# A change to a kernel

A Trainium2 kernel in raw Bass. Each change is traced through the code before it is run; then its result is given, and at the end why.

## The inputs

From the reference program:

~~~python
D_MODEL = 1024
BATCH = 1
SEQ = 256
DEPTH = 1
GRID_W = 64
CTX_LEN = 256
ATT_HEADS = 16
ATT_KV_HEADS = 4
ATT_HEAD_DIM = 64
ATT_GROUP = ATT_HEADS // ATT_KV_HEADS
WINDOW = 128
ATT_BLOCK = 128
ROPE_BASE = 10000.0
ATT_SCALE = ATT_HEAD_DIM ** -0.5
ML_HEADS = 4
ML_QK_DIM = 128
ML_V_DIM = 256
ML_CHUNK = 128
D_FF = 2816
CONV_W = 3
EPS = 1e-6
NEG_INF = -1e30
ATT_Q_W = ATT_HEADS * ATT_HEAD_DIM
ATT_KV_W = ATT_KV_HEADS * ATT_HEAD_DIM
ML_QK_W = ML_HEADS * ML_QK_DIM
ML_V_W = ML_HEADS * ML_V_DIM
ML_GATE_W = 2 * 2 * ML_HEADS
IN_SPLITS = (ATT_Q_W, ATT_KV_W, ATT_KV_W, ML_QK_W, ML_QK_W, ML_V_W, ML_V_W, ML_GATE_W, D_MODEL, D_MODEL)
IN_W = ATT_Q_W + 2 * ATT_KV_W + 2 * ML_QK_W + 2 * ML_V_W + ML_GATE_W + 2 * D_MODEL
DEPTH_2 = 2
HEAD_DIM = 64
H_FOX = 8
H_SB = 8
N_HEADS = H_FOX + H_SB
MIX_WIDTH = N_HEADS * HEAD_DIM
ATTN_IN = 3 * MIX_WIDTH + H_FOX
CONV_WIDTH = D_MODEL
CONV_K = 3
FFN_CONV_K = 3
Q_BLOCK = 128
N_ATTN = (DEPTH_2 + 1) // 2
def setup_inputs(seed=0):
    out = dict(first_inputs(seed))
    for name, value in second_inputs(seed + 1).items():
        if name != "x":
            out[name + "_2"] = value
    return out
def setup_inputs(seed=0):
    import zlib
    import numpy as np
    out = dict(_drawn_inputs(seed))
    spreads = {}
    factors = {'norm1_w': 8.0,
     'q_norm_w': 8.0,
     'k_norm_w': 8.0,
     'attn_sink': 8.0,
     'ml_norm_w': 25.28,
     'norm2_w': 7.335,
     'conv_b': 7.72,
     'attn_norm_2': 2.929,
     'fox_q_gain_2': 23.746,
     'fox_k_gain_2': 8.0,
     'sb_q_gain_2': 39.201,
     'sb_k_gain_2': 35.077,
     'conv_norm_2': 8.0,
     'ffn_norm_2': 8.0}
    for name, (base, spread) in spreads.items():
        noise = np.random.default_rng([zlib.crc32(name.encode()), seed]).standard_normal(out[name].shape)
        drawn = base * np.exp(spread * noise) if base else spread * noise
        out[name] = jnp.asarray(drawn.astype(out[name].dtype))
    for name, factor in factors.items():
        out[name] = (out[name] * factor).astype(out[name].dtype)
    return out
~~~

## The kernel

This version passes the check below. Parts that the changes do not touch are left out, as marked.

~~~python
import concourse.bass as bass
from concourse import mybir
from contextlib import ExitStack
import numpy as np
P = 128
D = 1024
KC = D // P
T = 256
HD = 64
FF = 2816
NF = FF // P
RING = 6
NEG = -1e30
EPS = 1e-6
W_IN_JOBS = (["mk"] * 4 + ["mq"] * 4 + ["mv"] * 4 + ["ak"] * 2 + ["mv"] * 4 + ["av"] * 2 + ["aq"] * 8 + ["mo"] * 8
# ... lines 16 to 24 left out
MOD_FIRST = 2 * KC
GM0 = W_IN_JOBS.index("gm")
STREAM = [("mod", n) for n in range(MOD_FIRST)] + [("w", s) for s in range(GM0)]
# ... lines 28 to 47 left out
C_IDENT, C_ONES, C_MASKA, C_SELQ = 0, 128, 256, 384
C_KEEP = 512
# ... lines 50 to 62 left out
A_KT, A_QT, A_V, A_AK, A_AV, A_AQ, A_MO, A_WORK = 0, 2048, 3072, 7168, 8192, 9216, 11264, 13312
A_END = A_WORK + 3584
GATE_P = 100
def build(nc, xc_d, crow_d, params_d, const_d, const1_d, const2_d, wgate_d, wf_d, stream_d, out_d):
# ... lines 67 to 69 left out
    with ctx:
# ... lines 71 to 77 left out
        X = sb("X", [P, KC, 2 * T])
        Hh = sb("Hh", [P, KC, 2 * T], f32r)
        Hl = sb("Hl", [P, KC, 2 * T], f32r)
# ... lines 81 to 83 left out
        K0 = sb("k0", [P, C_KEEP])
        KX = sb("kx", [P, C1_N])
        PR = sb("params", [P, N_PARAMS])
# ... lines 87 to 90 left out
        ROWS = sb("rows", [P, 768])
        NG = sb("ng", [P, 2, T])
        PS = ctx.enter_context(nc.psum_tensor("ps", [P, 8, 512], f32))
        ident = K0[:, C_IDENT:C_IDENT + P]
        ones = K0[:, C_ONES:C_ONES + P]
        maskA = K0[:, C_MASKA:C_MASKA + P]
        def pr(name, a=0, b=None, rows=slice(None)):
            lo, hi = PC[name]
            return PR[rows, lo + a:(hi if b is None else lo + b)]
        def ar(at, n, rows=slice(None)):
            return AR[rows, at:at + n]
# ... lines 102 to 107 left out
        moT = ar(A_MO, 2048).rearrange("p (b t) -> p b t", b=8)
        gaT = ar(A_V, 2048).rearrange("p (b t) -> p b t", b=8)
        gmT = ar(A_V + 2048, 2048).rearrange("p (b t) -> p b t", b=8)
        attN = ar(A_KT, 2048).rearrange("p (q n) -> p q n", q=2)
        mlN = X[:, :, T:2 * T]
        sq = ar(A_V, 4096).rearrange("p (k t) -> p k t", k=KC)
        work = ar(A_WORK, 3584)
# ... lines 115 to 158 left out
        S = {n: sem(n) for n in (
            "silu_c", "mod_acc", "sq_ready", "y0_done", "hh_done", "wg_hi", "evac_a", "gate_act", "em_done", "qk_sq",
            "row_act", "ctx_exp", "lat_exp", "ml_sq", "ml_act", "att_exp", "sink_act", "sig_done", "t_hi",
            "down_hi", "centre", "silu_done", "f_act", "sb_l", "sb_w", "fox_exp", "t2_hi", "cu_c", "mix_t",
            "x_ready", "newton", "h32_done", "hl_done", "small", "mod_ready", "evac_v", "gate_add", "gate_lf",
            "rows_ready", "em_arg", "ut_ready", "row_v", "rq_done", "arg_done", "pmul_done", "comb_done",
# ... lines 165 to 174 left out
        def _(sp):
            def load(r, m=None):
                if r >= RING:
                    kind, n = STREAM[r - RING]
# ... lines 179 to 186 left out
                src = stream_d[r] if m is None else stream_d[bass.ds(r + RING * m, 1)].rearrange("a p n -> p (a n)")
                sp.dma_start(raw[:, r % RING, :], src).then_inc(raw_in[r % RING], 16)
# ... lines 189 to 206 left out
        def _(pool):
            pool.dma_start(crow, crow_d).then_inc(s_crow, 16)
            pool.dma_start(K0[:, :], const_d).then_inc(s_k0, 16)
            pool.dma_start(PR[:, :], params_d).then_inc(s_par, 16)
            pool.dma_start(KX[:, :], const1_d).then_inc(s_kx, 16)
            pool.dma_start(ar(A_KT, KC * GATE_P), wgate_d).then_inc(s_wg, 16)
            def rest(s, m=None):
                pool.wait_ge(hi_done, s + 1 if m is None else s + 1 + RING * m)
                slot, rslot = s % RING, RAW_OF_W[s] % RING
                pool.tensor_tensor(wlo[:, slot, :], raw[:, rslot, :], whi[:, slot, :].bitcast(f32),
                                   ALU.subtract).then_inc(rest_done[0], 1)
# ... lines 218 to 225 left out
            while s < S_END:
# ... lines 227 to 233 left out
                else:
                    if s == S_ATT2:
# ... lines 236 to 238 left out
                        pool.dma_start(ar(A_MO, KC * 8), wf_d).then_inc(s_wf, 16)
# ... lines 240 to 244 left out
        for q, kind in enumerate(W_IN_JOBS):
            if kind in ("mv", "av"):
                gp_bank.append(None)
                gp_before.append(None)
                if W_IN_JOBS[q + 1] != kind:
                    share = 2 if kind == "mv" else 1
                    _n = {"a": _n["a"] + share, "v": _n["v"] + share}
            else:
                gp_bank.append(len(_own) % 2)
                gp_before.append(_own[-2] if len(_own) >= 2 else None)
                _own.append(q)
                who = "v" if kind in ("ak", "aq") else "a"
                _n = {**_n, who: _n[who] + 1}
# ... lines 258 to 264 stand in the diff
        def splittable(q, made=MOD_FIRST):
            t = q
            while t + 1 < S_END and t < q + RING:
                if any(kind == "mod" and n >= made for kind, n in STREAM[:RAW_OF_W[t + 1] - RING + 1]):
# ... lines 269 to 271 left out
        def unit(u):
            b, half, qt = u // 4, (u // 2) % 2, u % 2
            return b, half, qt, 16 * qt + 2 * b + half
# ... lines 275 to 279 left out
        def p_lat(h):
            return work[:, 768 * (h % 2):768 * (h % 2) + 768]
        def p_ctx(h):
            return work[:, 1536 + 1024 * (h % 2):2560 + 1024 * (h % 2)].rearrange("p (d n) -> p d n", d=2)
# ... lines 284 to 289 stand in the diff
        gg = lf
        q2 = ar(0, 4096).rearrange("p (b t) -> p b t", b=16)
        v2 = ar(4096, 2048).rearrange("p (t n) -> p t n", t=2)
        o2 = ar(6144, 2048).rearrange("p (q n) -> p q n", q=2)
        sbL = [ar(8192 + 384 * i, 384) for i in range(2)]
        sbS = [ar(8960 + 384 * i, 384) for i in range(2)]
        sbB = [ar(9728 + 384 * i, 384) for i in range(2)]
        sbW = [ar(10496 + 384 * i, 384) for i in range(2)]
        wf_raw = ar(A_MO, KC * 8)
        wfh = sb("wfh", [P, KC, 8], f32r)
        wfl = sb("wfl", [P, KC, 8], f32r)
        sqr2 = [ar(11392 + 256 * i, 256) for i in range(2)]
        fr = [ar(11904 + 256 * i, 256) for i in range(5)]
# ... lines 303 to 308 stand in the diff
        def fin_bank(i):
            return (6 if i < 8 else 0) + i % 2
        FFP = {S_FFN1: ("cw0", 0), S_FFN2: ("cw1", 1), S_FFN3: ("cw2", 2)}
        @block.tensor
        def _(pe):
            def mm3(out, lh, ll, rh, rl, start, stop):
                pe.matmul(out, lh, rh, start=start, stop=False, skip_group_check=True)
                pe.matmul(out, lh, rl, start=False, stop=False, skip_group_check=True)
                return pe.matmul(out, ll, rh, start=False, stop=stop, skip_group_check=True)
            def w(s, k):
                return whi[:, s % RING, k * P:(k + 1) * P], wlo[:, s % RING, k * P:(k + 1) * P]
            def product_t(s, out, c0, n, norm=None):
                for k in range(KC):
                    if norm is not None:
                        pe.wait_ge(S["hl_done"], HU[norm] + (2 * k + 2 if norm == 0 else k + 1))
                    mm = mm3(out, *w(s, k), Hh[:, k, c0:c0 + n], Hl[:, k, c0:c0 + n], k == 0, k == KC - 1)
                mm.then_inc(blk_done, 1)
            def product_n(s, width, k0, at, norm=None):
                for c in range(D // width):
# ... lines 328 to 331 left out
                    for half in range(width // wide):
                        cols = slice(width * c + wide * half, width * c + wide * half + wide)
                        wh_, wl_ = whi[:, s % RING, cols], wlo[:, s % RING, cols]
                        for tt, (out, first) in at(half):
                            tok = slice(tt * P, tt * P + P)
                            pe.matmul(out, Hh[:, k, tok], wh_, start=k == 0 and first, stop=False,
                                      skip_group_check=True)
                            pe.matmul(out, Hl[:, k, tok], wh_, start=False, stop=False, skip_group_check=True)
                            mm = pe.matmul(out, Hh[:, k, tok], wl_, start=False, stop=k == KC - 1,
                                           skip_group_check=True)
                mm.then_inc(blk_done, 1)
            def product_k(s, rh, rl, first, last):
                for n in range(KC):
                    mm = mm3(PS[:, n // 2, (n % 2) * T:(n % 2) * T + T], *w(s, n), rh, rl,
                             first and n % 2 == 0, last)
                mm.then_inc(blk_done, 1)
            def sumsq(n):
                width, bank = (2 * T, 1) if n == 0 else (T, 4)
                for k in range(KC):
                    pe.wait_ge(S["sq_ready"], 8 * n + k + 1)
                    mm = pe.matmul(PS[:, bank, 0:width], ones, sq[:, k, 0:width], start=k == 0, stop=k == KC - 1)
                mm.then_inc(S["ss_ready"], 1)
# ... lines 354 to 360 left out
            for k in range(KC):
                pe.wait_ge(S["hl_done"], 2 * k + 2)
                mm = mm3(PS[0:GATE_P, 2, :], wgh[:, k, :], wgl[:, k, :], Hh[:, k, :], Hl[:, k, :],
                         k == 0, k == KC - 1)
            mm.then_inc(S["gates_ps"], 1)
            def gp_job(q):
                kind, bank = W_IN_JOBS[q], gp_bank[q]
                if gp_before[q] is not None:
                    before = gp_before[q]
                    if W_IN_JOBS[before] in ("ak", "aq"):
                        pe.wait_ge(S["evac_v"], gp_after[before]["v"])
                    else:
                        pe.wait_ge(S["evac_a"], gp_after[before]["a"])
                wait_rest(pe, q)
                if kind == "mv":
                    i = q - (MV_A - 3 if q <= MV_A else MV_B - 3)
                    if q == MV_A - 3:
                        pe.wait_ge(S["silu_c"], 4)
                    if q == MV_B - 3:
                        wait_evacuated(pe, MV_A)
                    product_n(q, 512, 2 * i, lambda half: [(tt, (PS[:, 4 + tt, :], True)) for tt in range(4)])
                elif kind == "av":
                    if q == AV:
                        pe.wait_ge(S["ut_ready"], 1)
                    product_n(q, 256, 4 * (q - AV), lambda half: [
                        (tt, (PS[:, 2 + tt // 2, T * (tt % 2):T * (tt % 2) + T], tt % 2 == 0)) for tt in range(4)])
                else:
                    n = 2 * T if kind in ("mk", "ak") else T
                    product_t(q, PS[:, bank, 0:n], 0, n)
            def key_query_sums(i):
                pe.wait_ge(S["qk_sq"], i + 1)
                if i < 2:
                    mm = pe.matmul(PS[0:4, 7, :], K0[:, C_SELQ + 16 * i:C_SELQ + 16 * i + 4], sqr[i % 2],
                                   start=i == 0, stop=i == 1)
                else:
                    b = i - 2
                    mm = pe.matmul(PS[0:16, 6, 0:T], K0[:, C_SELQ + 16 * b:C_SELQ + 16 * b + 16],
                                   sqr[i % 2][:, 0:T], start=b == 0, stop=b == 7)
                mm.then_inc(S["st_done"], 1)
            pe.wait_ge(s_kx, 16)
            for q in range(28):
                gp_job(q)
                if q == 10:
# ... lines 404 to 407 left out
                    for tt in range(2):
                        mm = pe.transpose(PS[:, 3, 144 + 36 * tt:180 + 36 * tt], NG[0:36, 1, P * tt:P * tt + P],
                                          ident[0:36, 0:36])
                    mm.then_inc(S["u_t"], 1)
# ... lines 412 to 417 left out
            def decay_rows(h):
# ... lines 419 to 423 left out
                for d in range(2):
                    r = 32 * d + h
                    mm = pe.matmul(PS[:, 4, T * d:T * d + T], ident[0:36, r:r + 1].broadcast_to((36, P)),
                                   NG[0:36, 0, :], start=True, stop=True)
                mm.then_inc(S["bc_done"], 1)
            def ml_scores(h):
                if h >= 1:
                    pe.wait_ge(S["pmul_done"], 6 * h)
                for st in range(4):
                    mm = pe.matmul(PS[:, 2 + st // 2, T * (st % 2):T * (st % 2) + T], kT[:, h, P * st:P * st + P],
                                   qT[:, h, :], start=True, stop=True)
                mm.then_inc(S["qk_done"], 1)
            def ml_values(h):
# ... lines 437 to 439 left out
                for d in range(2):
                    for tt in range(2):
# ... lines 442 to 447 left out
                        for i, (st, prob) in enumerate(parts):
                            a, z = i == 0, i == len(parts) - 1
                            pe.matmul(PS[:, 5 + d, T * tt:T * tt + T], prob, mV[:, st, T * h:T * h + T],
                                      start=a, stop=z)
                            mm = pe.matmul(PS[:, 7, 2 * d + tt:2 * d + tt + 1], prob, ones[:, 0:1], start=a, stop=z)
                mm.then_inc(S["pv_done"], 1)
            pe.wait_ge(S["rq_done"], 2)
            wait_evacuated(pe, MO - 1)
            for h in range(5):
                if h < 4:
                    decay_rows(h)
                    ml_scores(h)
                    gp_job(28 + 2 * h)
                if h >= 1:
                    ml_values(h - 1)
                if h < 4:
                    gp_job(29 + 2 * h)
            pe.wait_ge(S["comb_done"], 28)
            pe.wait_ge(S["c_kept"], 2)
# ... lines 467 to 472 stand in the diff
                else:
                    pe.wait_ge(S["spread_ready"], 1)
                if i < 2:
                    src, rows, sel, n = akT[:, i, :], ROWS[0:4, 256:768], spread[0:4, P * i:P * i + P], 2 * T
                else:
                    b = i - 2
                    src, rows, sel, n = aqT[:, b, :], ROWS[0:16, 0:256], spread[0:16, P * b:P * b + P], T
                pe.matmul(PS[:, 2 + i % 2, 0:T], KX[:, C1_ROT:C1_ROT + P], src[:, 0:T], start=True, stop=True)
# ... lines 481 to 487 stand in the diff
                    pe.wait_ge(S["qk_fin"], 10)
                else:
                    pe.wait_ge(S["att_exp"], u - 1)
                rows = slice(HD * half, HD * half + HD)
                bank = 2 + u % 2
                pe.matmul(PS[:, bank, :], aqT[rows, b, P * qt:P * qt + P], akT[rows, b // 4, :],
                          start=True, stop=False, skip_group_check=True)
                cols, mask = (slice(P, 2 * P), maskA) if qt == 0 else (slice(0, P), KX[:, C1_MASKB:C1_MASKB + P])
                pe.matmul(PS[:, bank, cols], ident, mask, start=False, stop=True,
                          skip_group_check=True).then_inc(S["sc_done"], 1)
            def att_transposes(u):
                pe.wait_ge(S["att_exp"], u + 1)
                if u >= 2:
                    pe.wait_ge(S["pt_done"], u - 1)
                for kt in range(4):
                    mm = pe.transpose(PS[:, 4 + u % 2, P * kt:P * kt + P], a_P[u % 3][:, P * kt:P * kt + P], ident)
                mm.then_inc(S["tr_done"], 1)
            def att_values(u):
                b, half, qt, _ = unit(u)
# ... lines 507 to 513 stand in the diff
                kv = 2 * (b // 4) + half
                for kt in range(4):
                    mm = pe.matmul(PS[:, 6 + g % 2, at:at + HD], a_PT[u % 2][:, P * kt:P * kt + P],
                                   avN[:, kt, HD * kv:HD * kv + HD], start=kt == 0, stop=kt == 3)
                mm.then_inc(S["av_done"], 1)
            for u in range(34):
                if u < 32:
                    att_scores(u)
                    if u % 4 == 0:
                        gp_job(GM0 + u // 4)
                if 1 <= u < 33:
                    att_transposes(u - 1)
# ... lines 526 to 545 stand in the diff
                wait_rest(pe, s)
                pe.wait_ge(S["down_lo"], i + 1)
                product_k(s, dh[:, i % 2, :], dl[:, i % 2, :], i == 0, i == KC - 1)
            pe.wait_ge(S["t_lo"], 2 * KC)
# ... lines 550 to 559 left out
            def ffn(f, norm):
                nf = FFN_STARTS.index(f)
# ... lines 562 to 612 left out
            for j in range(16):
# ... lines 614 to 617 left out
                if j == 1:
                    pe.wait_ge(S["wg_lo"], 2)
                    for k in range(KC):
                        mm = mm3(PS[0:8, 7, 0:T], wfh[:, k, :], wfl[:, k, :], Hh[:, k, 0:T], Hl[:, k, 0:T],
                                 k == 0, k == KC - 1)
                    mm.then_inc(S["gates2_ps"], 1)
# ... lines 624 to 630 left out
            def sb_scores(h):
                rows, b = half_of(h)
# ... lines 633 to 640 left out
            def sb_later(h):
# ... lines 642 to 644 left out
                bank = 4 + h % 2
                pe.matmul(PS[:, bank, 0:T], tri, sbS[h % 2][:, 0:T], start=True, stop=False, skip_group_check=True)
                pe.matmul(PS[:, bank, P:T], ones, sbS[h % 2][:, T:T + P], start=False, stop=True,
                          skip_group_check=True)
                pe.matmul(PS[:, bank, T:T + P], tri, sbS[h % 2][:, T:T + P], start=False, stop=True,
                          skip_group_check=True).then_inc(S["r_done"], 1)
            def sb_values(h):
                pe.wait_ge(S["sb_wm"], h + 1)
                v = slice(512 + HD * h, 512 + HD * h + HD)
                at = slice(HD * h, HD * h + HD)
                pe.matmul(PS[:, 6, at], sbW[h % 2][:, 0:P], v2[:, 0, v], start=True, stop=True)
                pe.matmul(PS[:, 7, at], sbW[h % 2][:, P:T], v2[:, 0, v], start=True, stop=False)
                pe.matmul(PS[:, 7, at], sbW[h % 2][:, T:T + P], v2[:, 1, v], start=False,
# ... lines 658 to 667 left out
                    sb_values(h - 2)
            def fox_scores(u):
                h, qt = u // 2, u % 2
                n = P * (qt + 1)
# ... lines 672 to 691 stand in the diff
                    pe.wait_ge(S["fox_pt"], u - 1)
                else:
                    pe.wait_ge(S["sb_arg"], 8)
                for kt in range(u % 2 + 1):
                    mm = pe.transpose(PS[:, 4 + u % 2, P * kt:P * kt + P], f_P[u % 3][:, P * kt:P * kt + P], ident)
                mm.then_inc(S["ft_done"], 1)
            def fox_values(u):
                h, qt = u // 2, u % 2
# ... lines 700 to 702 left out
                for kt in range(qt + 1):
                    mm = pe.matmul(PS[:, 6 + qt, HD * h:HD * h + HD], f_PT[u % 2][:, P * kt:P * kt + P],
                                   v2[:, kt, HD * h:HD * h + HD], start=kt == 0, stop=kt == qt)
                mm.then_inc(S["fv_done"], 1)
# ... lines 707 to 713 left out
            for i in (4, 5, 6, 7, 0, 1, 2, 3):
# ... lines 715 to 722 left out
                for tt in range(2):
                    mm = pe.transpose(PS[:, 4 + n % 2, P * tt:P * tt + P], o2[:, tt, P * i:P * i + P], ident)
                mm.then_inc(S["t2_ps"], 1)
# ... lines 726 to 751 left out
        def _(act):
            nxt = [0]
            def split_hi(s, m=None):
# ... lines 755 to 762 left out
                act.activation(whi[:, s % RING, :], raw[:, r % RING, :], ACT.Copy).then_inc(hi_done, 1)
# ... lines 764 to 768 left out
            for n in range(4):
                act.wait_ge(S["c_bc"], n + 1)
                act.activation(ar(A_MO + 512 * n, 512), PS[:, 4 + n, :], ACT.Silu).then_inc(S["silu_c"], 1)
# ... lines 772 to 783 left out
            def rsqrt_start(n):
                width, bank = (2 * T, 1) if n == 0 else (T, 4)
# ... lines 786 to 790 left out
            def norm_hi(n, u, shift=None):
# ... lines 792 to 794 left out
                if shift is None:
                    act.activation(out, h32[:, u % 4, :], ACT.Copy).then_inc(S["hh_done"], 1)
# ... lines 797 to 824 left out
            def evac(q, made=MOD_FIRST):
                kind, bank = W_IN_JOBS[q], gp_bank[q]
                if kind != "mv" or q in (MV_A, MV_B):
                    act.wait_ge(blk_done, q + 1)
                if kind == "mk":
                    if q == 0:
                        act.wait_ge(S["wg_lo"], 1)
                    act.activation(kT[:, q, :], PS[:, bank, :], ACT.Copy, scale=float(P) ** -0.5)\
                       .then_inc(S["evac_a"], 1)
                elif kind == "mq":
                    act.activation(qT[:, q - 4, :], PS[:, bank, 0:T], ACT.Copy).then_inc(S["evac_a"], 1)
                elif kind == "mv" and q in (MV_A, MV_B):
                    for tt in range(2):
                        at = 0 if q == MV_A else 512
                        act.activation(mV[:, tt, at:at + 512], PS[:, 4 + tt, :], ACT.Copy).then_inc(S["evac_a"], 1)
                elif kind == "av" and q > AV:
                    act.activation(avN[:, 0:2, :].rearrange("p t n -> p (t n)"), PS[:, 2, :], ACT.Copy)\
                       .then_inc(S["evac_a"], 1)
                elif kind in ("mo", "ga", "gm"):
# ... lines 844 to 850 stand in the diff
                    if i >= 2:
                        act.wait_ge(S["st_done"], i - 1)
                    else:
                        act.wait_ge(S["ut_ready"], 1)
                    act.activation(sqr[i % 2][:, 0:n], PS[:, bank, 0:n], ACT.Square).then_inc(S["qk_sq"], 1)
                splits_upto(splittable(q, made))
            for q in range(28):
                evac(q)
# ... lines 859 to 861 left out
            for i, (rows, bank, n) in enumerate(((4, 7, 2 * T), (16, 6, T))):
                y = work[0:rows, 1024 + 512 * i:1024 + 512 * i + n]
                act.wait_ge(S["st_done"], 2 if i == 0 else 10)
                act.activation(y, PS[0:rows, bank, 0:n], ACT.Ln, bias=epsc[0:rows], scale=1.0 / HD)\
# ... lines 866 to 869 left out
            for h in range(5):
                if h < 4:
                    if h >= 2:
                        act.wait_ge(S["pv_done"], h - 1)
# ... lines 874 to 879 left out
                    evac(28 + 2 * h)
                    act.activation(p_lat(h), p_lat(h), ACT.Exp).then_inc(S["lat_exp"], 1)
                if h >= 1:
                    act.wait_ge(S["comb_done"], 7 * h)
                    for tt in range(2):
                        if h > 1 or tt > 0:
                            act.wait_ge(S["ml_sq"], 2 * (h - 1) + tt)
                        act.activation(ROWJ[:, :], mlN[:, 4 * tt + h - 1, :], ACT.Square,
                                       accum_out=mss[:, 4 * tt + h - 1:4 * tt + h]).then_inc(S["ml_sq"], 1)
                if h < 4:
                    evac(29 + 2 * h)
            act.wait_ge(S["ml_sq"], 8)
# ... lines 892 to 901 stand in the diff
                if u >= 3:
                    act.wait_ge(S["tr_done"], u - 2)
                act.activation(a_P[u % 3], PS[:, 2 + u % 2, :], ACT.Exp, bias=nmx[:, col:col + 1],
                               accum_out=rsum[:, col:col + 1]).then_inc(S["att_exp"], 1)
                if u % 4 == 1:
                    evac(GM0 + u // 4, MOD_FIRST + u)
# ... lines 908 to 922 stand in the diff
                    act.wait_ge(blk_done, S_BRANCH + 3 * (i - 2) + 5)
                act.activation(dh[:, i % 2, :], work[:, 1536 + 256 * (i % 2):1792 + 256 * (i % 2)], ACT.Copy)\
                   .then_inc(S["down_hi"], 1)
                splits_upto(S_BRANCH + 3 * i + 1 + RING)
            splits_upto(S_FFN1 + 4)
            def norm(n, shift=None):
                act.preload_act_table_set("natural_log_exp_and_others")
# ... lines 930 to 933 left out
            def ffn(f):
                nf, base = FFN_STARTS.index(f), DOWN[f]
                act.preload_act_table_set("silu_and_others")
                splits_upto(f + 5)
                def step(i, m=None):
# ... lines 939 to 963 left out
                    act.activation(dh[:, slot, :], TC[slot][1 - gate], ACT.Copy).then_inc(S["down_hi"], 1)
# ... lines 965 to 977 left out
            act.activation(wfh[:, :, :].rearrange("p k n -> p (k n)"), wf_raw, ACT.Copy).then_inc(S["wg_hi"], 1)
# ... lines 979 to 987 left out
            for j in range(16):
# ... lines 989 to 992 left out
                if j == 4:
                    act.wait_ge(S["f_add"], 1)
                    act.activation(fr[1][0:8, :], fr[0][0:8, :], ACT.Abs).then_inc(S["f_act"], 1)
                    act.wait_ge(S["f_act"], 1)
                    act.activation(fr[1][0:8, :], fr[1][0:8, :], ACT.Exp, scale=-1.0).then_inc(S["f_act"], 1)
                    act.wait_ge(S["f_act"], 2)
                    act.activation(fr[1][0:8, :], fr[1][0:8, :], ACT.Ln, bias=1.0).then_inc(S["f_act"], 1)
# ... lines 1000 to 1022 left out
            for u in range(16):
                h, qt = u // 2, u % 2
# ... lines 1025 to 1030 left out
            for n in range(8):
                i = (n + 4) % 8
                act.wait_ge(S["t2_ps"], n + 1)
                act.activation(Hh[:, i, 0:T], PS[:, 4 + n % 2, 0:T], ACT.Copy).then_inc(S["t2_hi"], 1)
# ... lines 1035 to 1040 left out
            for i in range(KC):
# ... lines 1042 to 1045 left out
                act.activation(mixC[i % 2], PS[:, 4 + (3 * i) % 4, 0:T], ACT.Copy).then_inc(S["cu_c"], 1)
# ... lines 1047 to 1056 left out
                act.activation(dh[:, i % 2, :], mixT[i % 2], ACT.Copy).then_inc(S["down_hi"], 1)
# ... lines 1058 to 1062 left out
        def _(dve):
            chain = [0]
            def link(ins):
                chain[0] += 1
                ins.then_inc(S["v_chain"], 1)
                dve.wait_ge(S["v_chain"], chain[0])
# ... lines 1069 to 1102 left out
            def norm(n, scale, shift=None):
                width, bank = (2 * T, 1) if n == 0 else (T, 4)
# ... lines 1105 to 1114 left out
                for u in range(units + 1):
# ... lines 1116 to 1126 left out
                    if u >= 1:
                        w_ = u - 1
                        k, v = chunk(w_)
                        dve.wait_ge(S["hh_done"], HU[n] + w_ + 1)
# ... lines 1131 to 1134 left out
                        else:
                            dve.scalar_tensor_tensor(Hl[:, k, v * T:v * T + T], h32[:, w_ % 4, :], shift(w_), hi,
                                                     ALU.add, ALU.subtract).then_inc(S["hl_done"], 1)
# ... lines 1138 to 1159 left out
            dve.tensor_tensor(uu[0:36], gt[0:36], b0[0:36], ALU.subtract).then_inc(S["rows_ready"], 1)
# ... lines 1161 to 1164 left out
            dve.tensor_tensor(NG[0:36, 1, :], NG[0:36, 0, :], b0[0:36, 0:T], ALU.subtract).then_inc(S["em_arg"], 1)
            def evac(q):
                kind, bank = W_IN_JOBS[q], gp_bank[q]
                if kind == "mv" and q in (MV_A, MV_B):
                    dve.wait_ge(blk_done, q + 1)
                    for tt in range(2, 4):
                        at = 0 if q == MV_A else 512
                        dve.tensor_copy(mV[:, tt, at:at + 512], PS[:, 4 + tt, :]).then_inc(S["evac_v"], 1)
                elif kind == "av" and q > AV:
                    dve.wait_ge(blk_done, q + 1)
                    dve.tensor_copy(avN[:, 2:4, :].rearrange("p t n -> p (t n)"), PS[:, 3, :])\
                       .then_inc(S["evac_v"], 1)
                elif kind == "ak":
                    dve.wait_ge(S["qk_sq"], q - AK + 1)
                    dve.tensor_scalar(akT[:, q - AK, :], PS[:, bank, :], pr("kn"), None, ALU.mult)\
                       .then_inc(S["evac_v"], 1)
                elif kind == "aq":
                    dve.wait_ge(S["qk_sq"], q - AQ + 3)
                    dve.tensor_scalar(aqT[:, q - AQ, :], PS[:, bank, 0:T], qgain, None, ALU.mult)\
                       .then_inc(S["evac_v"], 1)
# ... lines 1185 to 1200 left out
            def combine(h):
                dve.wait_ge(S["pv_done"], h + 1)
# ... lines 1203 to 1213 left out
                for tt in range(2):
                    dve.wait_ge(S["comb_done"], 7 * h + 4 + tt)
# ... lines 1216 to 1218 left out
            for h in range(5):
                if h < 4:
                    dve.wait_ge(S["bc_done"], h + 1)
                    if h >= 2:
                        dve.wait_ge(S["pv_done"], h - 1)
# ... lines 1224 to 1236 left out
                    for (d, st, t0, width, mask), at in zip(LAT, LAT_AT):
                        dve.tensor_tensor(p_lat(h)[:, at:at + width], p_lat(h)[:, at:at + width],
# ... lines 1239 to 1243 left out
            newton(ms_v, ms_y, ms_t, ms_r, mss, 1.0 / T, S["ml_norm"], lambda x: dve.wait_ge(S["ml_act"], x))
            dve.wait_ge(S["ml_norm"], 1)
            for g in range(4):
                dve.tensor_tensor(mlN[:, 2 * g:2 * g + 2, :], mlN[:, 2 * g:2 * g + 2, :],
                                  ms_r[:, 2 * g:2 * g + 2].unsqueeze(2).broadcast_to((P, 2, T)), ALU.mult)\
                   .then_inc(S["ml_norm"], 1)
            def make_spread(blocks):
                n = 2 * blocks
                dve.tensor_copy(spread[0:n, 0:P * blocks].rearrange("r (h d) -> r h d", d=HD),
                                ident[0:n, 0:n].unsqueeze(2).broadcast_to((n, n, HD))).then_inc(S["spread_ready"], 1)
            make_spread(8)
# ... lines 1255 to 1260 stand in the diff
                dve.wait_ge(S["rot_done"], i + 1)
                dve.tensor_tensor(rt[0], x[:, 0:T], cos, ALU.mult)
                link(dve.tensor_tensor(rt[1], PS[:, 2 + i % 2, 0:T], sin, ALU.mult))
                link(dve.tensor_tensor(rt[0], rt[0], rt[1], ALU.add))
                if i < 2:
# ... lines 1266 to 1271 stand in the diff
                    _, _, _, col = unit(u)
                    dve.wait_ge(S["sc_done"], u + 1)
                    dve.tensor_reduce(nmx[:, col:col + 1], PS[:, 2 + u % 2, :], AX.X, ALU.max, negate=True)\
                       .then_inc(S["att_max"], 1)
# ... lines 1276 to 1282 left out
                if 1 <= u < 33:
                    w_ = u - 1
                    dve.wait_ge(S["tr_done"], w_ + 1)
                    if w_ >= 2:
                        dve.wait_ge(S["av_done"], w_ - 1)
                    dve.tensor_copy(a_PT[w_ % 2], PS[:, 4 + w_ % 2, :]).then_inc(S["pt_done"], 1)
                if u >= 10 and (u - 2) % 8 == 0 or u == 33:
                    g = (u - 2) // 8 - 1 if u < 33 else 3
                    dve.wait_ge(S["av_done"], 8 * g + 8)
                    dve.tensor_copy(attN[:, :, 256 * g:256 * g + 256],
                                    PS[:, 6 + g % 2, :].rearrange("p (q n) -> p q n", q=2)).then_inc(S["pv_out"], 1)
            dve.wait_ge(mod_done, mod_ops(6 * KC - 1))
            link(dve.tensor_tensor(MODB[:, :], MODB[:, :], pr("b_mod", 16, 48), ALU.add))
            dve.wait_ge(S["att_max"], 64)
            dve.wait_ge(S["att_exp"], 32)
            dve.tensor_tensor(esk, nmx, pr("sink"), ALU.add).then_inc(S["sink_add"], 1)
            dve.wait_ge(S["sink_act"], 1)
            link(dve.tensor_tensor(rsum, rsum, esk, ALU.add))
            link(dve.reciprocal(rinv, rsum))
            dve.wait_ge(S["pv_out"], 4)
# ... lines 1303 to 1327 stand in the diff
                t = work[:, 2048 + 256 * (i % 2):2304 + 256 * (i % 2)]
                dve.wait_ge(blk_done, S_BRANCH + (0 if i == 0 else 3 * i - 1) + 2)
                dve.tensor_tensor(y, pa, gaT[:, i, :], ALU.mult).then_inc(S["mix_y"], 1)
                dve.tensor_tensor(t, pm, gmT[:, i, :], ALU.mult).then_inc(S["mix_y"], 1)
# ... lines 1332 to 1334 left out
                dve.tensor_tensor(dl[:, i % 2, :], y, dh[:, i % 2, :].bitcast(f32), ALU.subtract)\
                   .then_inc(S["down_lo"], 1)
            dve.scalar_tensor_tensor(sc2, MODB[:, 16:24], 1.0, pr("norm2"), ALU.add, ALU.mult)\
# ... lines 1338 to 1348 left out
            def ffn(f):
# ... lines 1350 to 1354 left out
                def copy_taps(i, m=None):
                    lo = PC[cw][0] + 8 * i
                    src = PR[:, lo:lo + 8] if m is None else PR[:, bass.ds(lo + 16 * m, 8)]
                    dve.tensor_copy(cwb[:, i % 2, :], src).then_inc(S["cw_copy"], 1)
                def rest(s, m=None):
                    dve.wait_ge(hi_done, s + 1 if m is None else s + 1 + RING * m)
                    dve.tensor_tensor(wlo[:, s % RING, :], raw[:, RAW_OF_W[s] % RING, :],
                                      whi[:, s % RING, :].bitcast(f32), ALU.subtract).then_inc(rest_done[1], 1)
# ... lines 1363 to 1423 left out
            for bank in range(4):
                dve.tensor_copy(v2[:, bank // 2, 512 * (bank % 2):512 * (bank % 2) + 512], PS[:, bank, :])\
                   .then_inc(S["evac_v"], 1)
            for j in range(16):
                dve.wait_ge(S["qk_sq"], 10 + j + 1)
                dve.tensor_copy(q2[:, j, :], PS[:, 4 + j % 2, 0:T]).then_inc(S["evac_v"], 1)
                if j == 3:
                    dve.wait_ge(S["gates2_ps"], 1)
                    dve.tensor_scalar(fr[0][0:8, :], PS[0:8, 7, 0:T], pr("fb", rows=slice(0, 8)), None, ALU.add)\
                       .then_inc(S["f_add"], 1)
                if j == 5:
                    dve.wait_ge(S["f_act"], 3)
                    link(dve.scalar_tensor_tensor(fr[2][0:8, :], fr[0][0:8, :], 0.0, fr[1][0:8, :],
                                                  ALU.min, ALU.subtract))
                    link(dve.memset(fr[0], 1.0))
                    dve.tensor_tensor_scan(fr[3][0:8, :], fr[0][0:8, :], fr[2][0:8, :], 0.0, ALU.mult, ALU.add)\
# ... lines 1440 to 1445 stand in the diff
                    finish_qk(j - 8)
            row_rstd(3)
            for h in range(10):
                if h < 8:
# ... lines 1450 to 1456 left out
                    dve.scalar_tensor_tensor(lb, z, 0.0, L, ALU.min, ALU.subtract).then_inc(S["sb_sp"], 1)
# ... lines 1458 to 1473 left out
            for qt in range(2):
                dve.tensor_copy(o2[:, qt, 512:1024], PS[:, 6 + qt, :]).then_inc(S["sb_out"], 1)
            for u in range(17):
                if u < 16:
                    h, qt = u // 2, u % 2
                    col = 8 * qt + h
                    dve.wait_ge(S["fs_done"], u + 1)
                    dve.tensor_reduce(foxnm[:, col:col + 1], PS[:, 2 + u % 2, 0:P * (qt + 1)], AX.X, ALU.max,
                                      negate=True).then_inc(S["fox_max"], 1)
                if u >= 1:
                    w_ = u - 1
                    dve.wait_ge(S["ft_done"], w_ + 1)
                    if w_ >= 2:
                        dve.wait_ge(S["fv_done"], w_ - 1)
                    n = P * (w_ % 2 + 1)
                    dve.tensor_copy(f_PT[w_ % 2][:, 0:n], PS[:, 4 + w_ % 2, 0:n]).then_inc(S["fox_pt"], 1)
# ... lines 1490 to 1538 left out
    per = D // width
# ... lines 1540 to 1555 left out
def layout(inp):
    w_mod = inp["w_mod"][0]
    w_in = inp["w_in"][0]
    at = np.cumsum([0, 1024, 256, 256, 512, 512, 1024, 1024, 16, 1024, 1024])
    aq, ak, av, mq, mk, mv, mo, mg, ga, gm = (int(a) for a in at[:10])
# ... lines 1561 to 1571 left out
    rows = np.concatenate([np.arange(HD * h, HD * h + HD) for h in order])
# ... lines 1573 to 1612 left out
    for name, src in (("qn", "q_norm_w"), ("kn", "k_norm_w"), ("foxq", "fox_q_gain_2"), ("foxk", "fox_k_gain_2"),
                      ("sbq", "sb_q_gain_2"), ("sbk", "sb_k_gain_2")):
# ... lines 1615 to 1676 left out
~~~

## The check

Each version is built for the chip and then run in the instruction-level simulator with its race detector on. The run must end, and the outputs must be finite and agree with the reference within bounds. A version can fail by a data race, a semaphore race, a deadlock, NaN or inf, wrong values, a read of memory that it has not written, or a refusal by the build. The simulator fills memory that was never written with NaN and refuses most reads of bytes that still belong to an earlier tile.

## Change 1, to the kernel above

~~~diff
--- before.py
+++ after.py
@@ -258,7 +258,7 @@
             gp_after.append(_n)
         MV_A, MV_B = (q for q in range(1, GM0) if W_IN_JOBS[q] == "mv" != W_IN_JOBS[q + 1])
         AV = W_IN_JOBS.index("av")
-        AK, AQ, MO = (W_IN_JOBS.index(kind) for kind in ("ak", "aq", "mo"))
+        AK, AQ, MO, GA = (W_IN_JOBS.index(kind) for kind in ("ak", "aq", "mo", "ga"))
         def wait_evacuated(eng, q):
             eng.wait_ge(S["evac_a"], gp_after[q]["a"])
             eng.wait_ge(S["evac_v"], gp_after[q]["v"])
@@ -284,6 +284,7 @@
         a_P = [work[:, 512 * i:512 * i + 512] for i in range(3)]
         a_PT = [work[:, 1536 + 512 * i:2048 + 512 * i] for i in range(2)]
         rt = [work[:, 2560:2816], work[:, 2816:3072]]
+        ml32 = [work[:, 1536 + 256 * i:1792 + 256 * i] for i in range(3)]
         spread = work[:, 0:1024]
         sqr = [work[:, 0:512], work[:, 512:1024]]
         gt, gl, lf, bb, on, b0, uu = (work[:, 512 * i:512 * i + 512] for i in range(7))
@@ -303,6 +304,8 @@
         rr2 = [work[:, 2048 + 256 * i:2304 + 256 * i] for i in range(6)]
         f_P = [work[:, 256 * i:256 * i + 256] for i in range(3)]
         f_PT = [work[:, 768 + 256 * i:1024 + 256 * i] for i in range(2)]
+        cfk, cfq, selr = Hh[:, 3, T:2 * T], Hh[:, 4, T:2 * T], Hh[:, 5, T:T + 8]
+        identr, maskr = Hh[:, 0, T:T + P], [Hh[:, 1, T:2 * T], Hh[:, 2, T:2 * T]]
         foxnm, foxsum, foxinv = SM[:, 292:308], SM[:, 308:324], SM[:, 324:340]
         tri = KX[:, C2_TRI:C2_TRI + 128]
         strict = KX[:, C2_MS:C2_MS + 384]
@@ -467,6 +470,16 @@
             for half in range(2):
                 pe.matmul(PS[:, 6 + half, :], ones[64:65, :], c_kept[half], start=True, stop=True)\
                   .then_inc(S["c_bc"], 1)
+            def ml_transposes(i):
+                pe.wait_ge(S["ml_norm"], 5)
+                if i >= 2:
+                    pe.wait_ge(S["ml_m32"], i - 1)
+                else:
+                    pe.wait_ge(S["c_moved"], 2)
+                for tt in range(2):
+                    mm = pe.transpose(PS[:, 6 + i % 2, P * tt:P * tt + P],
+                                      mlN[:, 4 * tt + i // 2, P * (i % 2):P * (i % 2) + P], ident)
+                mm.then_inc(S["t_ps"], 1)
             for i in range(10):
                 if i >= 2:
                     pe.wait_ge(S["qk_fin"], i - 1)
@@ -481,7 +494,8 @@
                 pe.matmul(PS[:, 4 + i % 2, 0:n], sel, rows,
                           start=True, stop=True).then_inc(S["rot_done"], 1)
                 if i >= 2:
-                    gp_job(36 + i - 2)
+                    gp_job(GA + i - 2)
+                    ml_transposes(i - 2)
             def att_scores(u):
                 b, half, qt, col = unit(u)
                 if u < 4:
@@ -507,7 +521,7 @@
                 pe.wait_ge(S["pt_done"], u + 1)
                 g = u // 8
                 if u == 0:
-                    pe.wait_ge(S["c_moved"], 2)
+                    pe.wait_ge(S["ml_m32"], 8)
                 if g >= 2 and u % 8 == 0:
                     pe.wait_ge(S["pv_out"], g - 1)
                 at = 256 * qt + HD * ((2 * b + half) % 4)
@@ -526,20 +540,14 @@
                 if u >= 2:
                     att_values(u - 2)
             wait_evacuated(pe, S_BRANCH - 1)
-            for i in range(KC):
-                pe.wait_ge(S["ml_norm"], 5)
-                if i >= 2:
-                    pe.wait_ge(S["ml_m32"], i - 1)
-                for tt in range(2):
-                    mm = pe.transpose(PS[:, 2 + i % 2, P * tt:P * tt + P],
-                                      mlN[:, 4 * tt + i // 2, P * (i % 2):P * (i % 2) + P], ident)
-                mm.then_inc(S["t_ps"], 1)
+            pe.wait_ge(S["pt_done"], 32)
             for i in range(KC):
                 pe.wait_ge(S["att_norm"], 1)
-                if i >= 2:
-                    pe.wait_ge(S["t_lo"], KC + i - 1)
+                if i >= 4:
+                    pe.wait_ge(S["t_lo"], KC + i - 3)
                 for tt in range(2):
-                    mm = pe.transpose(PS[:, i % 2, P * tt:P * tt + P], attN[:, tt, P * i:P * i + P], ident)
+                    mm = pe.transpose(PS[:, (0, 1, 4, 5)[i % 4], P * tt:P * tt + P], attN[:, tt, P * i:P * i + P],
+                                      ident)
                 mm.then_inc(S["t_ps"], 1)
             def branch_down(i):
                 s = S_BRANCH + (3 * i + 4 if i < KC - 1 else 3 * KC - 1)
@@ -672,20 +680,17 @@
                 rows, b = half_of(h)
                 if u < 2:
                     pe.wait_ge(S["sb_sp"], 16)
-                    pe.wait_ge(S["cf_ready"], 2)
+                    pe.wait_ge(S["cf_ready"], 3)
                     pe.wait_ge(S["qk_fin"], 26)
                 else:
                     pe.wait_ge(S["fox_exp"], u - 1)
-                out = PS[:, 2 + u % 2, 0:n]
-                pe.matmul(out, q2[rows, 8 + b, P * qt:P * qt + P], q2[rows, 12 + b, 0:n], start=True, stop=False,
+                out, sel = PS[:, 2 + u % 2, 0:T], selr[:, h:h + 1]
+                pe.matmul(out, sel.broadcast_to((P, P)), cfk, start=True, stop=False, skip_group_check=True)
+                pe.matmul(out, cfq[:, P * qt:P * qt + P], sel.broadcast_to((P, T)), start=False, stop=False,
                           skip_group_check=True)
-                sel = ident[0:8, h:h + 1]
-                pe.matmul(out, sel.broadcast_to((8, P)), fr[4][0:8, 0:n], start=False, stop=False,
-                          skip_group_check=True)
-                pe.matmul(out, fr[3][0:8, P * qt:P * qt + P], sel.broadcast_to((8, n)), start=False, stop=False,
-                          skip_group_check=True)
-                pe.matmul(PS[:, 2 + u % 2, P * qt:P * qt + P], ident, maskA, start=False, stop=True,
-                          skip_group_check=True).then_inc(S["fs_done"], 1)
+                pe.matmul(out, identr, maskr[qt], start=False, stop=False, skip_group_check=True)
+                pe.matmul(PS[:, 2 + u % 2, 0:n], q2[rows, 8 + b, P * qt:P * qt + P], q2[rows, 12 + b, 0:n],
+                          start=False, stop=True, skip_group_check=True).then_inc(S["fs_done"], 1)
             def fox_transposes(u):
                 pe.wait_ge(S["fox_exp"], u + 1)
                 if u >= 2:
@@ -844,7 +849,8 @@
                     if q == MO:
                         act.wait_ge(S["c_kept"], 2)
                     dst = {"mo": moT, "ga": gaT, "gm": gmT}[kind][:, (q - MO) % KC, :]
-                    act.activation(dst, PS[:, bank, 0:T], ACT.Copy).then_inc(S["evac_a"], 1)
+                    act.activation(dst, PS[:, bank, 0:T], ACT.Sigmoid if kind == "ga" else ACT.Copy)\
+                       .then_inc(S["evac_a"], 1)
                 elif kind in ("ak", "aq"):
                     i = q - AK if kind == "ak" else q - AQ + 2
                     n = 2 * T if kind == "ak" else T
@@ -892,10 +898,14 @@
             act.activation(ms_y, mss, ACT.Ln, bias=epsc, scale=1.0 / T).then_inc(S["ml_act"], 1)
             act.wait_ge(S["ml_act"], 1)
             act.activation(ms_y, ms_y, ACT.Exp, scale=-0.5).then_inc(S["ml_act"], 1)
-            for q in range(36, 44):
-                if q == 36:
-                    act.wait_ge(S["pv_done"], 4)
-                evac(q)
+            act.preload_act_table_set("sigmoid_and_others")
+            act.activation(ar(A_MO, 2048), ar(A_MO, 2048), ACT.Sigmoid).then_inc(S["sig_done"], 1)
+            act.wait_ge(S["pv_done"], 4)
+            for i in range(KC):
+                evac(GA + i)
+                act.wait_ge(S["ml_m32"], i + 1)
+                act.activation(Hh[:, i, T:2 * T], ml32[i % 3], ACT.Copy).then_inc(S["t_hi"], 1)
+            act.preload_act_table_set("natural_log_exp_and_others")
             for u in range(32):
                 _, _, _, col = unit(u)
                 act.wait_ge(S["att_max"], 2 * u + 2)
@@ -908,15 +918,11 @@
             act.wait_ge(S["sink_add"], 1)
             act.activation(esk, esk, ACT.Exp).then_inc(S["sink_act"], 1)
             splits_upto(S_BRANCH + RING - 1)
-            act.preload_act_table_set("sigmoid_and_others")
-            for at in (A_MO, A_V, A_V + 2048):
-                act.activation(ar(at, 2048), ar(at, 2048), ACT.Sigmoid).then_inc(S["sig_done"], 1)
-            for i in range(KC):
-                act.wait_ge(S["ml_m32"], i + 1)
-                act.activation(Hh[:, i, T:2 * T], a_P[i % 3][:, 0:T], ACT.Copy).then_inc(S["t_hi"], 1)
             for i in range(KC):
                 act.wait_ge(S["t_ps"], KC + i + 1)
-                act.activation(Hh[:, i, 0:T], PS[:, i % 2, 0:T], ACT.Copy).then_inc(S["t_hi"], 1)
+                act.activation(Hh[:, i, 0:T], PS[:, (0, 1, 4, 5)[i % 4], 0:T], ACT.Copy).then_inc(S["t_hi"], 1)
+            act.preload_act_table_set("sigmoid_and_others")
+            act.activation(ar(A_V + 2048, 2048), ar(A_V + 2048, 2048), ACT.Sigmoid).then_inc(S["sig_done"], 1)
             for i in range(KC):
                 act.wait_ge(S["mix_y"], 3 * i + 3)
                 if i >= 2:
@@ -1255,6 +1261,19 @@
             for half in range(2):
                 dve.wait_ge(S["c_bc"], 5 + half)
                 dve.tensor_copy(c_lat[:, 512 * half:512 * half + 512], PS[:, 6 + half, :]).then_inc(S["c_moved"], 1)
+            def ml_operand(j):
+                if j < KC:
+                    dve.wait_ge(S["sig_done"], 1)
+                    dve.wait_ge(S["t_ps"], j + 1)
+                    if j >= 3:
+                        dve.wait_ge(S["t_lo"], j - 2)
+                    dve.scalar_tensor_tensor(ml32[j % 3], PS[:, 6 + j % 2, 0:T], pr("mlnorm", j, j + 1),
+                                             moT[:, j, :], ALU.mult, ALU.mult).then_inc(S["ml_m32"], 1)
+                if j >= 1:
+                    w_ = j - 1
+                    dve.wait_ge(S["t_hi"], w_ + 1)
+                    dve.tensor_tensor(Hl[:, w_, T:2 * T], ml32[w_ % 3], Hh[:, w_, T:2 * T].bitcast(f32),
+                                      ALU.subtract).then_inc(S["t_lo"], 1)
             cos, sin = KX[:, C1_COS:C1_COS + T], KX[:, C1_SIN:C1_SIN + T]
             for i in range(10):
                 x = akT[:, i, :] if i < 2 else aqT[:, i - 2, :]
@@ -1266,6 +1285,10 @@
                     link(dve.tensor_tensor(x[:, T:2 * T], x[:, T:2 * T], PS[:, 4 + i % 2, T:2 * T], ALU.mult))
                 dve.tensor_tensor(x[:, 0:T], rt[0], PS[:, 4 + i % 2, 0:T], ALU.mult).then_inc(S["qk_fin"], 1)
                 dve.wait_ge(S["qk_fin"], i + 1)
+                if i >= 3:
+                    ml_operand(i - 3)
+            for j in (7, 8):
+                ml_operand(j)
             dve.wait_ge(S["c_moved"], 2)
             for u in range(34):
                 if u < 32:
@@ -1303,25 +1326,11 @@
             attH = ar(A_KT, 2048).rearrange("p (h d) -> p h d", d=HD)
             dve.tensor_tensor(attH, attH, rinv.unsqueeze(2).broadcast_to((P, 32, HD)), ALU.mult)\
                .then_inc(S["att_norm"], 1)
-            dve.wait_ge(S["sig_done"], 1)
-            for i in range(KC + 1):
-                if i < KC:
-                    dve.wait_ge(S["t_ps"], i + 1)
-                    if i >= 3:
-                        dve.wait_ge(S["t_lo"], i - 2)
-                    dve.scalar_tensor_tensor(a_P[i % 3][:, 0:T], PS[:, 2 + i % 2, 0:T],
-                                             pr("mlnorm", i, i + 1), moT[:, i, :], ALU.mult, ALU.mult)\
-                       .then_inc(S["ml_m32"], 1)
-                if i >= 1:
-                    w_ = i - 1
-                    dve.wait_ge(S["t_hi"], w_ + 1)
-                    dve.tensor_tensor(Hl[:, w_, T:2 * T], a_P[w_ % 3][:, 0:T], Hh[:, w_, T:2 * T].bitcast(f32),
-                                      ALU.subtract).then_inc(S["t_lo"], 1)
             for i in range(KC):
                 dve.wait_ge(S["t_hi"], KC + i + 1)
-                dve.tensor_tensor(Hl[:, i, 0:T], PS[:, i % 2, 0:T], Hh[:, i, 0:T].bitcast(f32), ALU.subtract)\
-                   .then_inc(S["t_lo"], 1)
-            dve.wait_ge(S["sig_done"], 3)
+                dve.tensor_tensor(Hl[:, i, 0:T], PS[:, (0, 1, 4, 5)[i % 4], 0:T], Hh[:, i, 0:T].bitcast(f32),
+                                  ALU.subtract).then_inc(S["t_lo"], 1)
+            dve.wait_ge(S["sig_done"], 2)
             for i in range(KC):
                 pa, pm = (PS[:, 4 + 2 * (i % 2) + j, 0:T] for j in range(2))
                 y = work[:, 1536 + 256 * (i % 2):1792 + 256 * (i % 2)]
@@ -1440,6 +1449,20 @@
                        .then_inc(S["cf_ready"], 1)
                     dve.wait_ge(S["cf_ready"], 1)
                     dve.tensor_scalar(fr[4][0:8, :], fr[3][0:8, :], -1.0, None, ALU.mult).then_inc(S["cf_ready"], 1)
+                    dve.wait_ge(S["cf_ready"], 2)
+                    for rows_r, src in ((cfk, fr[4]), (cfq, fr[3])):
+                        link(dve.tensor_scalar(rows_r, K0[:, 0:T], 0.0, None, ALU.mult))
+                        link(dve.tensor_copy(rows_r[0:8, :], src[0:8, :]))
+                        link(dve.tensor_tensor(rows_r[32:40, :], src[0:8, :], rows_r[0:8, :].bitcast(f32),
+                                               ALU.subtract))
+                    link(dve.tensor_scalar(selr, K0[:, 0:8], 0.0, None, ALU.mult))
+                    link(dve.tensor_copy(selr[0:8, :], ident[0:8, 0:8]))
+                    link(dve.tensor_copy(selr[32:40, :], ident[32:40, 32:40]))
+                    link(dve.tensor_copy(identr, ident))
+                    for qt in range(2):
+                        link(dve.tensor_scalar(maskr[qt], K0[:, 0:T], 0.0, None, ALU.mult))
+                        link(dve.tensor_copy(maskr[qt][:, P * qt:P * qt + P], maskA))
+                    dve.memset(fr[0], 1.0).then_inc(S["cf_ready"], 1)
                 if j in (6, 10, 14):
                     row_rstd((j - 6) // 4)
                 if j >= 8:
~~~

### Trace

1. Hunks in diff order.
 - `GA` is a new job index.
 - `ml32` is three 256-column buffers at work 1536..2304.
 - `cfk`, `cfq`, `selr`, `identr` and `maskr` are views of `Hh` columns T:2T, blocks 0 to 5.
 - `ml_transposes` moves into the ten-trip key/query loop, on banks 6 and 7.
 - `att_values(0)` waits `ml_m32` 8 instead of `c_moved`.
 - The attN transposes use banks 0, 1, 4, 5.
 - `fox_scores` becomes three f32r matmuls plus the q·k one, and waits `cf_ready` 3.
 - ACT takes ga through Sigmoid, mo's sigmoid early and gm's late.
 - DVE gets `ml_operand` in its rotation loop, loses the old block, and builds the fox operands at j == 5.

2. Does the interleaved loop deadlock? PE trip i posts `rot_done`, then runs `gp_job(GA+i-2)`, then `ml_transposes(i-2)`.
 - Trip 2: the job waits the evacuation two own jobs earlier, a mo job that ACT finished in the h loop. The transposes wait `ml_norm` 5 and `c_moved` 2, both raised by DVE before its rotation loop. `t_ps` becomes 1.
 - DVE trip 3 needs `rot_done` 4. PE trip 3 needs `qk_fin` 2, so it is reached. `ml_operand(0)` then needs `sig_done` 1 and `t_ps` 1, and `ml_m32` becomes 1.
 - ACT `evac(GA)` needs GA's block, run on PE trip 2. It then waits `ml_m32` 1 and raises `t_hi` 1.
 - DVE trip 4: `ml_operand(1)` needs `t_ps` 2 from PE trip 3, then `t_hi` 1.

3. Middle and last trips. PE trip 6 runs `gp_job(GA+4)`, which needs GA+2 evacuated; ACT reaches that after `ml_m32` 2, given on DVE trip 4. `ml_transposes(4)` waits `ml_m32` 3, from `ml_operand(2)` on DVE trip 5, which needs only `rot_done` 6, already issued. Last: PE trip 9 gives `t_ps` 8. DVE runs `ml_operand(6)` on trip 9, then 7 and 8 after the loop; 8 needs `t_hi` 8, for which ACT needs job GA+7 (PE trip 9) and `ml_m32` 8. The chain always points backward.

4. Could ACT, held on `ml_m32`, starve PE of weights? `evac` ends in `splits_upto(splittable(q, made))`, with t at most q+RING. The ga weights precede GM0, and `STREAM` up to there holds only the first 16 mod entries, so the `n >= made` test does not stop them. GA+4's split is issued about six jobs ahead. No starvation appears, though `split_hi`'s own waits are left out.

5. Banks 6 and 7. The c broadcasts there are read by DVE before `c_moved` 2, which `ml_transposes(0)` and (1) wait for. From i = 2, `pe.wait_ge(S["ml_m32"], i - 1)` means operand i-2 has left the same bank. `att_values(0)` waits `ml_m32` 8, so both banks are drained before attention output lands; that also implies `c_moved` on DVE's path. Rotation uses banks 2 to 5 and jobs use 0 and 1, so no engine meets another there.

6. Is `ml32` free? Its last older users are `p_ctx`, read by `ml_values`, and PE waits `comb_done` 28 before this loop. `spread` ends at 1024 and `rt` begins at 2560, so neither overlaps. Reuse: `ml_operand(j)` waits `t_lo` j-2, after operand j-3's residue was taken, itself after its `t_hi`. Later `a_PT` covers 1536..2560, and DVE writes it only after `ml_operand(8)` waited `t_hi` 8. The read of `ml32` by the residue follows a wait on ACT, which followed `ml_m32`: the same-engine hazard is closed by a semaphore.

7. `Hh[:, i, T:2T]` is now written before attention. Who still reads the old contents? On PE the gate projection, mk, ak, mv and av read those tokens. mo, ga and gm use `n = T` from column 0. All readers precede job 28, and ACT has waited `blk_done` past GA, so PE's reads are finished. `Hl` follows `t_hi` on the same path.

8. The sigmoid over `A_MO` reads ACT's own mo evacuations. Is a wait present? After `evac(35)` stand `ml_sq` 8 and `ml_act` 1, raised by later ACT instructions. The Trainium skill's TensorE page calls the ACT queue strict FIFO, so these put the mo writes behind. ga is written after `pv_done` 4, so the mV bytes under `gaT` are no longer read. `sig_done` is 1 for mo and 2 for gm, and DVE waits exactly 1 and 2. The natural_log_exp set is reloaded before the attention exponentials; Copy is in every set.

9. attN transposes. `wait_evacuated(pe, S_BRANCH - 1)` frees banks 0 and 1, and `pt_done` 32 frees 4 and 5. For i = 4, `t_lo` 9 means operand 0 was subtracted from bank 0; for i = 7, `t_lo` 12 means operand 3. ACT and DVE index the same tuple. DVE reads each bank after ACT's `t_hi`. PE's `t_lo` 16 still stands before the branch products refill 4 to 7.

10. Fox operands. `rows_r` is zeroed over 128 partitions from `K0[:, 0:T]`, the identity and ones, finite and loaded at the start. Rows 0:8 take the rounded value, rows 32:40 the residue; both inputs of that subtract start at partition 0, so the different-quadrant hazard is absent, and every step is a `link`. `selr` column h is one at rows h and 32+h, because `ident[32:40, 32:40]` is an 8×8 identity. So `sel.broadcast_to((P, P))` against `cfk` gives hi + lo of -F[k], and `cfq` against the broadcast gives F[q].

11. Mask and extent. `maskr[0]` holds maskA in 0:128, `maskr[1]` in 128:256, zeros elsewhere, matching the old position `P * qt`. The first matmul starts over 0:T, so later ones accumulate everywhere. For qt = 0 columns 128:256 are written but readers take 0:n. Adding q·k last to 0 or -1e30 is finite.

12. `cf_ready` goes 1 (scan), 2 (negation), 3 (memset of `fr[0]`, last read by the scan). Every operand's `link` wait precedes it, so PE's wait for 3 covers them. Layer-two users shown write `Hh[:, i, 0:T]` only; the FFN's buffers are left out. A step-0 f32r moving operand is on TensorE; the Trainium skill does not say anything against it.

13. Weighing. No fault was followed to an end. The riskiest new access is the transposes into banks 6 and 7, closed by the `c_moved` 2, `ml_m32` i-1 and `ml_m32` 8 waits; next are the `Hh` views, closed by `cf_ready` 3. What stays open is an unseen user of the T:2T half or a builder rule on f32r operands. The forecast is a pass.

Verdict before the run: it passes the check (chance of passing: 82 in 100).

### Result

The version passed the check.

## Why change 1 passed

A near version failed with a data race:

~~~text
PsumBankConflict: PSUM bank conflict (core 0): PE WRITE(ps) and the earlier PE WRITE(ps) both use PSUM bank 2, partitions 0-31, and nothing orders them: the earlier instruction is PE instruction #4645 and engine PE is only synchronized with PE instructions through #4638. PSUM collision: two Tensor Engine matmuls from different row tiles (stationary operands at SBUF partitions 0 and 64, tiling mode 64x128) write the same PSUM bank quadrant (partitions 0-127 and 0-127) without ordering. The PE array runs different row tiles of one tiling mode concurrently; on trn2 this is NRT error 1004 (PSUM_COLLISION) at 4 or more fp32 columns per matmul and silently wrong sums at 1-2 columns.
[cut]
~~~

From that version to this one:

~~~diff
--- before.py
+++ after.py
@@ -305,5 +305,5 @@
         f_P = [work[:, 256 * i:256 * i + 256] for i in range(3)]
         f_PT = [work[:, 768 + 256 * i:1024 + 256 * i] for i in range(2)]
-        cfk, cfq, selr = Hh[0:40, 3, T:2 * T], Hh[0:40, 4, T:2 * T], Hh[0:40, 5, T:T + 8]
+        cfk, cfq, selr = Hh[:, 3, T:2 * T], Hh[:, 4, T:2 * T], Hh[:, 5, T:T + 8]
         identr, maskr = Hh[:, 0, T:T + P], [Hh[:, 1, T:2 * T], Hh[:, 2, T:2 * T]]
         foxnm, foxsum, foxinv = SM[:, 292:308], SM[:, 308:324], SM[:, 324:340]
@@ -686,6 +686,6 @@
                     pe.wait_ge(S["fox_exp"], u - 1)
                 out, sel = PS[:, 2 + u % 2, 0:T], selr[:, h:h + 1]
-                pe.matmul(out, sel.broadcast_to((40, P)), cfk, start=True, stop=False, skip_group_check=True)
-                pe.matmul(out, cfq[:, P * qt:P * qt + P], sel.broadcast_to((40, T)), start=False, stop=False,
+                pe.matmul(out, sel.broadcast_to((P, P)), cfk, start=True, stop=False, skip_group_check=True)
+                pe.matmul(out, cfq[:, P * qt:P * qt + P], sel.broadcast_to((P, T)), start=False, stop=False,
                           skip_group_check=True)
                 pe.matmul(out, identr, maskr[qt], start=False, stop=False, skip_group_check=True)
@@ -1452,9 +1452,9 @@
                     dve.wait_ge(S["cf_ready"], 2)
                     for rows_r, src in ((cfk, fr[4]), (cfq, fr[3])):
-                        link(dve.tensor_scalar(rows_r, K0[0:40, 0:T], 0.0, None, ALU.mult))
+                        link(dve.tensor_scalar(rows_r, K0[:, 0:T], 0.0, None, ALU.mult))
                         link(dve.tensor_copy(rows_r[0:8, :], src[0:8, :]))
                         link(dve.tensor_tensor(rows_r[32:40, :], src[0:8, :], rows_r[0:8, :].bitcast(f32),
                                                ALU.subtract))
-                    link(dve.tensor_scalar(selr, K0[0:40, 0:8], 0.0, None, ALU.mult))
+                    link(dve.tensor_scalar(selr, K0[:, 0:8], 0.0, None, ALU.mult))
                     link(dve.tensor_copy(selr[0:8, :], ident[0:8, 0:8]))
                     link(dve.tensor_copy(selr[32:40, :], ident[32:40, 32:40]))
~~~

The most fragile place is `fox_scores`, where four matmuls accumulate into one bank, `PS[:, 2 + u % 2, ...]`. The last contracts 64 partitions, `q2[rows, 8 + b, ...]`, and for some heads those start at partition 64.

`cfk, cfq, selr = Hh[:, 3, T:2 * T], Hh[:, 4, T:2 * T], Hh[:, 5, T:T + 8]` keeps it right. With `sel.broadcast_to((P, P))`, the first two matmuls contract all 128 partitions, as `identr` does, so they occupy no separate row tile of the 64-row mode. The zeroing from `K0[:, 0:T]` makes the added rows finite and without effect on the sum.

The near version used `Hh[0:40, ...]` and `broadcast_to((40, P))`. Forty rows starting at 0 take a 64-row tile. The message names exactly that: stationary operands at partitions 0 and 64, mode 64x128, both writing bank 2, with no order. One of the pair is a forty-row matmul, since only those matmuls differ in the repair; the other is likely the q·k matmul of a head at partition 64. The message identifies the earlier instruction only as PE instruction #4645 and does not number the later one. If both belong to one unit, the full-height `identr` matmul between them did not make the checker treat them as ordered.

The rule comes from the message, and the Trainium skill's PSUM page agrees: different row tiles may not access one bank at once, and software must order them.

On a chip. No chip run of this version is shown, and a pass in the simulator leaves that open.

The trace in hindsight. The forecast was right, but no step decided the real risk. Steps 10 and 11 check values, masks and the extent of the fox group, yet leave untested which row tiles its matmuls occupy.

Step 3 is false in "which needs only `rot_done` 6": `ml_operand(2)` also waits `sig_done` 1 and `t_ps` 3, which PE raises on trip 4, and `ml_operand(1)` ahead of it waits `t_hi` 1. All are raised earlier, so the chain still holds.

Step 4 rests partly on left-out lines: `split_hi`, the rest of `STREAM` and `RAW_OF_W`. The pass settles, for the checker, its weight doubt and step 13's doubts over unseen users of the T:2T half and f32r operands.

To carry over. When matmuls of different contraction heights accumulate into one PSUM bank, work out each one's row tile from its start partition and rounded height. Two different row tiles of one tiling mode that write one bank and quadrant need an order, or another cure such as operands zero-padded to all 128 partitions as here.
